# A change to a kernel

A Trainium2 kernel in raw Bass. Each change is traced through the code before it is run; then its result is given, and at the end why.

## The inputs

From the reference program:

~~~python
D_MODEL = 1024
BATCH = 1
SEQ = 512
DEPTH = 2
CHUNK = 64
D_MIX = D_MODEL
GDN_HEADS = 4
GDN_HEAD_DIM = 128
GDN_WIDTH = GDN_HEADS * GDN_HEAD_DIM
GDN_CONV = 4
CONV_WIDTH = D_MIX - GDN_WIDTH
CONV_KERNEL = 31
D_FF = 2816
NORM_EPS = 1e-6
Q0 = 0
K0 = Q0 + GDN_WIDTH
V0 = K0 + GDN_WIDTH
Z0 = V0 + GDN_WIDTH
A0 = Z0 + GDN_WIDTH
B0 = A0 + GDN_HEADS
G0 = B0 + GDN_HEADS
IN_COLS = G0 + 2 * CONV_WIDTH
kernel_name = "hybrid_gdn_conformer_conv_macaron"
_drawn_inputs = setup_inputs
def setup_inputs(seed: int = 0) -> dict:
    key = jax.random.key(seed)
    ks = jax.random.split(key, 24)
    L, D = DEPTH, D_MODEL
    nrm = lambda k, s, fan: jax.random.normal(k, s, jnp.float32) * (fan ** -0.5)
    gain = lambda k, s: 1.0 + 0.05 * jax.random.normal(k, s, jnp.float32)
    dt = jnp.exp(jax.random.uniform(ks[9], (L, GDN_HEADS), jnp.float32, math.log(1e-3), math.log(1e-1)))
    return {
        "x": jax.random.normal(ks[0], (BATCH, SEQ, D), jnp.float32),
        "ffn1_norm_pre": gain(ks[1], (L, D)),
        "ffn1_w_in": nrm(ks[2], (L, D, 2 * D_FF), D),
        "ffn1_w_out": nrm(ks[3], (L, D_FF, D), D_FF),
        "ffn1_norm_post": gain(ks[4], (L, D)),
        "mix_norm_pre": gain(ks[5], (L, D)),
        "mix_w_in": nrm(ks[6], (L, D, IN_COLS), D),
        "gdn_conv_w": nrm(ks[7], (L, GDN_CONV, 3 * GDN_WIDTH), GDN_CONV),
        "gdn_a_log": jnp.log(jax.random.uniform(ks[8], (L, GDN_HEADS), jnp.float32, 1.0, 16.0)),
        "gdn_dt_bias": dt + jnp.log(-jnp.expm1(-dt)),
        "gdn_out_norm": gain(ks[10], (L, GDN_HEAD_DIM)),
        "cm_dw_w": nrm(ks[11], (L, CONV_KERNEL, CONV_WIDTH), CONV_KERNEL),
        "cm_dw_b": 0.02 * jax.random.normal(ks[12], (L, CONV_WIDTH), jnp.float32),
        "cm_ln_g": gain(ks[13], (L, CONV_WIDTH)),
        "cm_ln_b": 0.02 * jax.random.normal(ks[14], (L, CONV_WIDTH), jnp.float32),
        "mix_w_out": nrm(ks[15], (L, D_MIX, D), D_MIX),
        "mix_norm_post": gain(ks[16], (L, D)),
        "ffn2_norm_pre": gain(ks[17], (L, D)),
        "ffn2_w_in": nrm(ks[18], (L, D, 2 * D_FF), D),
        "ffn2_w_out": nrm(ks[19], (L, D_FF, D), D_FF),
        "ffn2_norm_post": gain(ks[20], (L, D)),
        "block_norm": gain(ks[21], (L, D)),
    }
def setup_inputs(seed=0):
    import zlib
    import numpy as np
    out = dict(_drawn_inputs(seed))
    spreads = {}
    factors = {'cm_ln_b': 3.093}
    for name, (base, spread) in spreads.items():
        noise = np.random.default_rng([zlib.crc32(name.encode()), seed]).standard_normal(out[name].shape)
        drawn = base * np.exp(spread * noise) if base else spread * noise
        out[name] = __import__('jax').numpy.asarray(drawn.astype(out[name].dtype))
    for name, factor in factors.items():
        out[name] = (out[name] * factor).astype(out[name].dtype)
    return out
~~~

## The kernel

This version passes the check below. Parts that the changes do not touch are left out, as marked.

~~~python
from contextlib import ExitStack
import concourse.bass as bass
from concourse import mybir
F32 = mybir.dt.float32
F32R = mybir.dt.float32r
BF16 = mybir.dt.bfloat16
ALU = mybir.AluOpType
ACT = mybir.ActivationFunctionType
AX_X = mybir.AxisListType.X
P = 128
SLOTS = 4
EPS = 1e-6
class Steps:
    def __init__(self, eng, sem):
        self.eng, self.sem, self.n = eng, sem, 0
    def done(self, ins):
        self.n += 1
        ins.then_inc(self.sem, 1)
        return self.n
    def need(self, n):
        self.eng.wait_ge(self.sem, n)
    def link(self, ins):
        self.need(self.done(ins))
def trunk_kernel(nc, x, ffn1_norm_pre, ffn1_w_in, ffn1_w_out, ffn1_norm_post, mix_norm_pre, mix_w_in,
# ... lines 25 to 27 left out
    L, D = ffn1_norm_pre.shape
    T = x.shape[1]
    FF = ffn1_w_out.shape[1]
    H = gdn_a_log.shape[1]
    DH = gdn_out_norm.shape[1]
    GW = H * DH
    GTAPS, CTAPS = gdn_conv_w.shape[1], cm_dw_w.shape[1]
    CW = cm_dw_w.shape[2]
    KD = D // P
    KF = FF // P
    NC = T // P
    CT = CW // P
    assert (KD, KF, NC, H, CT, DH, T) == (8, 22, 4, 4, 4, P, 512)
    K0, V0, Z0, A0 = GW, 2 * GW, 3 * GW, 4 * GW
    G0 = A0 + 2 * H
# ... lines 43 to 53 left out
    GAINS = [ffn1_norm_pre, ffn1_norm_post, mix_norm_pre, mix_norm_post, ffn2_norm_pre, ffn2_norm_post,
             block_norm]
    G_F1PRE, G_F1POST, G_MPRE, G_MPOST, G_F2PRE, G_F2POST, G_BLOCK = range(0, 7 * KD, KD)
    C_QKV = 7 * KD
    C_DWB = C_QKV + GTAPS * 3 * H
    C_LNG, C_LNB, C_OUT = C_DWB + CT, C_DWB + 2 * CT, C_DWB + 3 * CT
# ... lines 60 to 67 left out
        return nc.alloc_sbuf_tensor_at(name, shape, dt, offset=base + offset)
# ... lines 69 to 99 left out
    kdec = at("kdec", [P, H, NC, P], F32, o_h + 8192)
# ... lines 101 to 107 left out
    ksq = at("ksq", [P, 2 * H, T], F32, o_h + 49664)
# ... lines 109 to 112 left out
    GN = ["ab", "xa", "na", "lnv", "g", "eb", "beta", "egc", "egl", "dgl", "ekd", "bk", "kd", "rq8", "ss",
          "rq", "rk", "oss", "orr"]
    gt = {}
    for n, name in enumerate(GN):
        w = 32
        gt[name] = at("gate_" + name, [P, w], F32, o_gate + 128 * n)
# ... lines 119 to 122 left out
    Dm = at("Dm", [P, H, NC, P], F32, o_xh + 16384)
# ... lines 124 to 141 left out
    def const(name, shape, dt=F32, size=4):
        n = size
        for s in shape[1:]:
            n *= s
        t = at(name, shape, dt, co[0])
# ... lines 147 to 149 left out
    ones = const("ones", [P, P])
# ... lines 151 to 154 left out
    call = const("call", [P, L, NCONST])
    cur = const("cur", [P, NCONST])
    hcall = const("hcall", [P, L, 2, H])
    hcur = const("hcur", [P, 2, H])
    wabr = const("wabr", [P, L, KD, 2 * H])
# ... lines 160 to 165 left out
    eps = const("eps", [P, 1])
    YB = 4
    crows = at("crows", [P, L, 2, P], F32, o_h + NC * D * 4)
    assert base + co[0] <= nc.sbuf_usable_end, (base + co[0], nc.sbuf_usable_end)
    ctx = ExitStack()
    with ctx:
        def psum(name, shape):
            return ctx.enter_context(nc.psum_tensor(name, shape, F32))
        res = psum("res", [P, 4, T])
        stat = psum("stat", [P, T])
        bc = psum("bc", [P, T])
        pq = psum("pq", [P, 2, T])
        turned = [pq[:, 0, :], pq[:, 1, :], bc[:, :], stat[:, :]]
        def sem(name):
            return ctx.enter_context(nc.semaphore(name))
        raw_full = [sem(f"raw_full{i}") for i in range(SLOTS)]
        hi_full, lo_full, unit_done = sem("hi_full"), sem("lo_full"), sem("unit_done")
        s_load, s_rows, s_heads = sem("s_load"), sem("s_rows"), sem("s_heads")
        s_mask, s_seed, s_cc, s_seedv = sem("s_mask"), sem("s_seed"), sem("s_cc"), sem("s_seedv")
        s_seedg, blk_done = sem("s_seedg"), sem("blk_done")
        s_xturn, s_cturn, s_negA = sem("s_xturn"), sem("s_cturn"), sem("s_negA")
        x_turned, xn_ready, upd_ready = sem("x_turned"), sem("xn_ready"), sem("upd_ready")
        x_ready, xh_ready, xs_ready = sem("x_ready"), sem("xh_ready"), sem("xs_ready")
        cur_ready = sem("cur_ready")
        sq_ready, xsum, ysum = sem("sq_ready"), sem("xsum"), sem("ysum")
        ssq_full, root_ready, diag_ready, bc_full = sem("ssq_full"), sem("root_ready"), sem("diag_ready"), sem("bc_full")
        rs_ready = sem("rs_ready")
        gate_scaled, pair_free, silu_done, h_ready = sem("gate_scaled"), sem("pair_free"), sem("silu_done"), sem("h_ready")
        y_done = sem("y_done")
        dve_step, pair_step = sem("dve_step"), sem("pair_step")
        mix_free = sem("mix_free")
        sig_ready, cv_ready, act_kvqz, gate_hi = sem("sig_ready"), sem("cv_ready"), sem("act_kvqz"), sem("gate_hi")
# ... lines 198 to 204 stand in the diff
            sem(n) for n in ("ab_full", "na_ready", "ln_ready", "g_ready", "gc_full", "egc_ready", "dgl_ready",
                             "ekd_ready")]
        l2_sq, l2_full, l2_root = sem("l2_sq"), sem("l2_full"), sem("l2_root")
        lsum = sem("lsum")
        w_ready, e_full, d_exp, d_ready = sem("w_ready"), sem("e_full"), sem("d_exp"), sem("d_ready")
        job_full, vt_free, kt_free, kb_free, b_free, qk_free = [
            sem(n) for n in ("job_full", "vt_free", "kt_free", "kb_free", "b_free", "qk_free")]
        u1_ready, t1_full, t_ready, p_full, pm_ready, q_full, t_upd, tt_full, u_upd = [
            sem(n) for n in ("u1_ready", "t1_full", "t_ready", "p_full", "pm_ready", "q_full", "t_upd", "tt_full",
                             "u_upd")]
        ks_full, xd_ready, vn_full, vn_ready, o_full, o_free, su_full, s_ready = [
            sem(n) for n in ("ks_full", "xd_ready", "vn_full", "vn_ready", "o_full", "o_free", "su_full", "s_ready")]
        osq_ready, oss_ready, oroot, on_ready, ot_full, gm_ready, gh_ready = [
            sem(n) for n in ("osq_ready", "oss_ready", "oroot", "on_ready", "ot_full", "gm_ready", "gh_ready")]
        y_turn, y_copied, s_out = sem("y_turn"), sem("y_copied"), sem("s_out")
        NXR = 3 * KD
        NXQ, NYQ = 4 * (KD - 1), 3 * (KD - 1)
        ffn_w = [(ffn1_w_in, ffn1_w_out), (ffn2_w_in, ffn2_w_out)]
        block = ctx.enter_context(nc.Block())
        @block.sync
# ... lines 225 to 244 stand in the diff
            with sp.Fori(0, L) as l:
                def ffn(f):
                    w_in = ffn_w[f][0].rearrange("l (k p) c -> l p k c", p=P)
                    w_out = ffn_w[f][1].rearrange("l (k p) c -> l p k c", p=P)
                    with sp.Fori(0, KF // 2) as i:
                        for q in range(2):
# ... lines 251 to 254 left out
                    with sp.Fori(0, KD // 4) as i:
                        for q in range(4):
                            for part, (k0, nk) in enumerate(OUT_PARTS):
# ... lines 258 to 261 left out
                w_mix = mix_w_in.rearrange("l (k p) c -> l p k c", p=P)
                with sp.Fori(0, CT // 2) as i:
                    for q in range(4):
                        col = i * (2 * P) + (G0 + (q // 2) * P + (q % 2) * CW)
                        load(i * 4 + (MBASE + q), q, w_mix[l, :, :, bass.ds(col, P)], l)
                for n0, col0, step in ((2 * CT, K0, V0 - K0), (2 * CT + 2 * H, 0, Z0)):
                    with sp.Fori(0, 2) as i:
# ... lines 269 to 271 left out
                with sp.Fori(0, KD // 4) as i:
# ... lines 273 to 275 left out
            for c in range(NC):
                sp.wait_ge(y_copied, 2 * (c + 1))
                sp.dma_start(out[0, c * P:(c + 1) * P, :], xin[:, c, :]).then_inc(s_out, 16)
            sp.wait_ge(s_out, 16 * NC)
        @block.gpsimd
        def _(pool):
            pool.memset(ident[:], 0.0).then_inc(s_seed, 1)
            pool.memset(ones[:], 1.0).then_inc(s_seed, 1)
            pool.memset(eps[:], EPS).then_inc(s_seed, 1)
# ... lines 285 to 288 left out
            pool.affine_select(out=upper[:], in_=ones[:], compare_op=ALU.is_ge, fill=0.0, base=0,
                               pattern=[[1, P]], channel_multiplier=-1).then_inc(s_mask, 1)
            pool.affine_select(out=lowst[:], in_=ones[:], compare_op=ALU.is_ge, fill=0.0, base=-1,
                               pattern=[[-1, P]], channel_multiplier=1).then_inc(s_mask, 1)
            for n, s in enumerate(LEVELS[1:]):
# ... lines 294 to 315 left out
            with pool.Fori(0, L) as l:
# ... lines 317 to 333 left out
                    low(n, n, 8, l)
                ffn(0)
                residual(0, l)
                with pool.Fori(0, MIX_IN_U // 4) as i:
                    for q in range(4):
                        low(i * 4 + (MBASE + SLOTS + q), q, 8, l)
# ... lines 340 to 345 stand in the diff
                    off = 0 if src is u else PADC
                    for t in range(1, CT):
                        n = rnd * (CT - 1) + t
                        if rnd == 1:
                            pool.wait_ge(usq_ready, l * CT + t + 1)
                            if t == 1:
                                pool.wait_ge(usum_full, l + 1)
                        if t == 1:
                            ins = pool.tensor_tensor(lacc[:], src[:, 0, off:off + T], src[:, 1, off:off + T], ALU.add)
                        else:
                            pool.wait_ge(lsum, l * 2 * (CT - 1) + n - 1)
                            ins = pool.tensor_tensor(lacc[:], lacc[:], src[:, t, off:off + T], ALU.add)
                        ins.then_inc(lsum, 1)
# ... lines 359 to 367 left out
        def _(pe):
# ... lines 369 to 371 left out
            for k in range(KD):
                if k >= 4:
                    pe.wait_ge(x_turned, k - 3)
                for c in range(NC):
                    mm = pe.transpose(res[:, k % 4, c * P:(c + 1) * P], xin[:, c, k * P:(k + 1) * P], ident[:])
                mm.then_inc(s_xturn, 1)
            pe.wait_ge(s_rows, 16 * 13 * L)
            for l in range(L):
                for which, n in ((0, ROWS_A), (1, ROWS_B)):
                    pe.transpose(pq[:, 0, (2 * l + which) * P:(2 * l + which) * P + n], crows[0:n, l, which, :],
                                 ident[0:n, 0:n]).then_inc(s_cturn, 1)
            def tile(bank, slot, j, hi, lo, first, last):
                pe.matmul(res[:, bank, :], wh[:, slot, j, :], hi, start=first, stop=False)
                pe.matmul(res[:, bank, :], wh[:, slot, j, :], lo, start=False, stop=False)
                return pe.matmul(res[:, bank, :], wl[:, slot, j, :], hi, start=False, stop=last)
            def token_sums(src):
                for c in range(NC):
                    mm = pe.matmul(stat[:, c:c + 1], src[:, c * P:(c + 1) * P], ones[:, 0:1], start=True, stop=True)
# ... lines 390 to 396 left out
            def spread(q, l):
                pe.wait_ge(diag_ready, l * NST + q + 1)
                pe.matmul(bc[:, :], ones[:], diag[:].rearrange("p c t -> p (c t)"), start=True,
# ... lines 400 to 421 left out
            def ffn(f, l):
# ... lines 423 to 429 left out
                with pe.Fori(0, KD // 4) as i:
                    for q in range(4):
# ... lines 432 to 434 left out
                        for part, (k0, nk) in enumerate(OUT_PARTS):
# ... lines 436 to 447 left out
            with pe.Fori(0, L) as l:
# ... lines 449 to 457 left out
                for k in range(KD):
                    for n, (w_, x_) in enumerate(((wabh, xh), (wabh, xl), (wabl, xh))):
# ... lines 460 to 468 left out
                mixer_units(MIX_IN_U // 4 - 1, MIX_IN_U // 4)
                pe.wait_ge(g_ready, l + 1)
                pe.matmul(stat[:, 96:112], upper[:], gt["g"][:, 0:16], start=True, stop=True)
                pe.matmul(stat[:, 112:128], ones[:], gt["g"][:, 0:16], start=True, stop=True).then_inc(gc_full, 1)
                pe.wait_ge(mix_free, l * MIX_IN_U + MIX_IN_U)
                for h in range(H):
# ... lines 475 to 485 stand in the diff
                    for c in range(NC):
                        mm = pe.transpose(res[:, h, c * P:(c + 1) * P], vT[:, h, c * P:(c + 1) * P], ident[:])
                    mm.then_inc(job_full, 1)
                for h in range(H):
                    pe.wait_ge(vt_free, l * H + h + 1)
                    for c in range(NC):
                        mm = pe.transpose(res[:, h, c * P:(c + 1) * P], kT[:, h, c * P:(c + 1) * P], ident[:])
# ... lines 493 to 501 stand in the diff
                        s = slice(c * P, (c + 1) * P)
                        mm = pe.matmul(res[:, h, s], kT[:, h, s], kbT[:, h, s], start=True, stop=True)
                    mm.then_inc(job_full, 1)
                for h in range(H):
                    pe.wait_ge(b_free, l * H + h + 1)
                    for c in range(NC):
                        s = slice(c * P, (c + 1) * P)
                        mm = pe.matmul(res[:, h, s], kT[:, h, s], qT[:, h, s], start=True, stop=True)
                    mm.then_inc(job_full, 1)
                for h in range(H):
                    pe.wait_ge(u1_ready, l * H + h + 1)
                    pe.wait_ge(qk_free, l * H + h + 1)
                    for c in range(NC):
                        mm = pe.transpose(res[:, h, c * P:(c + 1) * P], Um[:, h, c, :], ident[:])
                    mm.then_inc(t1_full, 1)
                for n, s in enumerate(LEVELS[1:]):
                    for g in range(2):
# ... lines 519 to 522 left out
                        for j in range(8):
                            h, c = 2 * g + j // 4, j % 4
                            even = Tm[:, h, c, :].rearrange("p (b two e) -> p b two e", two=2, e=s)[:, :, 0, :]
                            mm = pe.matmul(pq[:, g, j * 64:(j + 1) * 64].rearrange("p (b e) -> p b e", e=s),
                                           Bm[:, h, c, :], even, start=True, stop=True)
                        mm.then_inc(p_full, 1)
                    for g in range(2):
                        pe.wait_ge(pm_ready, l * 12 + 2 * n + g + 1)
                        for j in range(8):
                            h, c = 2 * g + j // 4, j % 4
                            mm = pe.matmul(pq[:, g, j * 64:(j + 1) * 64], Um[:, h, c, :], pm[:, 4 * h + c, :],
# ... lines 534 to 539 left out
                    for g in range(2):
                        pe.wait_ge(t_upd, l * 12 + 2 * n + g + 1)
                        for j in range(8):
                            h, c = 2 * g + j // 4, j % 4
                            mm = pe.transpose(res[:, h, c * P:(c + 1) * P], Tm[:, h, c, :], ident[:])
                        mm.then_inc(tt_full, 1)
                    if n == 4:
                        pe.wait_ge(mu_ready, l + 1)
                        pe.matmul(bc[:, :], ones[:], ldiag[:].rearrange("p c t -> p (c t)"), start=True,
# ... lines 549 to 551 left out
                for c in range(NC):
                    s = slice(c * P, (c + 1) * P)
                    if c > 0:
                        pe.wait_ge(s_ready, l * NC + c)
                        for h in range(H):
                            mm = pe.matmul(pq[:, 0, h * P:(h + 1) * P], kbT[:, h, s], St[:, h, :], start=True,
# ... lines 558 to 560 left out
                    for h in range(H):
                        mm = pe.matmul(pq[:, 1, h * P:(h + 1) * P], Um[:, h, c, :], Xd[:, h, :], start=True,
                                       stop=True)
                    mm.then_inc(vn_full, 1)
                    if c > 0:
                        pe.wait_ge(o_free, l * NC + c)
                        for h in range(H):
                            pe.matmul(res[:, 2, h * P:(h + 1) * P], qT[:, h, s], St[:, h, :], start=True, stop=True)
                    pe.wait_ge(vn_ready, l * NC + c + 1)
                    for h in range(H):
                        mm = pe.matmul(res[:, 0, h * P:(h + 1) * P], kdec[:, h, c, :], vn[:, h, :], start=True,
                                       stop=True)
                    mm.then_inc(su_full, 1)
                    for h in range(H):
                        mm = pe.matmul(res[:, 3, h * P:(h + 1) * P], QK[:, h, c, :], vn[:, h, :], start=True,
# ... lines 576 to 580 left out
                    if c == 2:
                        pe.wait_ge(udiag, l + 1)
                        pe.matmul(bc[:, :], ones[:], ldiag[:].rearrange("p c t -> p (c t)"), start=True,
# ... lines 584 to 613 left out
            pe.wait_ge(xn_ready, (L + 1) * KD)
            for c in range(NC):
                for half in range(2):
# ... lines 617 to 619 left out
                    for k in range(4):
                        mm = pe.transpose(res[:, n % 4, k * P:(k + 1) * P], xt[:, half * 4 + k, c * P:(c + 1) * P],
# ... lines 622 to 624 left out
        def _(act):
            def high(n, slot, nk, l):
                act.wait_ge(raw_full[slot], l * (16 * PER_SLOT) + _slot_count(n, slot))
                act.wait_ge(unit_done, l * UNITS + n + 1)
                act.activation(wh[:, slot, 0:nk, :], raw[:, slot, 0:nk, :], ACT.Copy).then_inc(hi_full, 1)
            def _slot_count(n, slot):
                return (n - slot) * (16 // SLOTS) + 16
            def root(q, l, ss, dst, scale):
                act.wait_ge(ssq_full, l * NST + q + 1)
                act.activation(dst, ss, ACT.Sqrt, bias=eps[:, 0:1], scale=scale).then_inc(root_ready, 1)
            def inputs(stage, gain, l):
                for k in range(KD):
# ... lines 637 to 642 left out
                    act.activation(xh[:, k, :], xt[:, k, :], ACT.Copy,
                                   scale=cur[:, gain + k:gain + k + 1]).then_inc(xh_ready, 1)
# ... lines 645 to 649 left out
            def row_out(q, n, l):
                act.wait_ge(bc_full, l * NST + q + 2)
                act.activation(rs[:], bc[:, :], ACT.Copy).then_inc(rs_ready, 1)
            def y_tile(bank, m, gain, scale, stage, l):
                if m > 2:
                    act.wait_ge(ysum, l * NYQ + (stage * (KD - 1) + m - 2))
                act.activation(sqr[:, m % 2, :] if m else acc[:], res[:, bank, :], ACT.Square).then_inc(sq_ready, 1)
                act.activation(yg[:, m, :], res[:, bank, :], ACT.Copy,
                               scale=cur[:, gain + m:gain + m + 1]).then_inc(y_done, 1)
            def ffn(f, l):
# ... lines 660 to 681 left out
                        if v < 3 * KD:
                            high(u0 + IN_U + v, v % SLOTS, OUT_PARTS[v % 3][1], l)
                        elif f == 0 and v < 3 * KD + 3:
                            high(u0 + IN_U + v, v % SLOTS, 8, l)
                    act.wait_ge(unit_done, l * UNITS + (u0 + IN_U + 3 * m + 3 + SLOTS))
                    y_tile(m % 4, m, gain, 1.0, stage, l)
# ... lines 688 to 693 stand in the diff
            for l in range(L):
                act.activation(hcall[:, l, 0, :], hcall[:, l, 0, :], ACT.Exp).then_inc(s_negA, 1)
            with act.Fori(0, L) as l:
                for n in range(SLOTS):
                    high(n, n, 8, l)
                ffn(0, l)
# ... lines 700 to 703 left out
                for r in range(MIX_IN_U):
# ... lines 705 to 710 left out
                    elif r < 2 * CT + 3 * H:
# ... lines 712 to 715 left out
                        if n // H != 1:
                            act.wait_ge(act_kvqz, l * 4 * H + n + 1)
                            act.activation(ksq[:, n if n < H else n - H, :], dst, ACT.Square).then_inc(l2_sq, 1)
# ... lines 719 to 722 left out
                    if r == 2 * CT + 3 * H:
                        act.wait_ge(na_ready, l + 1)
                        act.activation(gt["na"][:, 0:16], gt["na"][:, 0:16], ACT.Exp).then_inc(ln_ready, 1)
                        act.wait_ge(ln_ready, l * 2 + 1)
                        act.activation(gt["eb"][:, 0:16], gt["eb"][:, 0:16], ACT.Exp)
                        act.activation(gt["lnv"][:, 0:16], gt["na"][:, 0:16], ACT.Ln, bias=1.0).then_inc(ln_ready, 1)
                act.wait_ge(gc_full, l + 1)
                act.activation(gt["egc"][:, 0:16], stat[:, 96:112], ACT.Exp)
                act.activation(gt["egl"][:, 0:16], stat[:, 112:128], ACT.Exp).then_inc(egc_ready, 1)
                act.wait_ge(dgl_ready, l + 1)
                act.activation(gt["ekd"][:, 0:16], gt["dgl"][:, 0:16], ACT.Exp).then_inc(ekd_ready, 1)
                for h in range(H):
# ... lines 735 to 745 stand in the diff
                for h in range(H):
                    act.wait_ge(t1_full, l * H + h + 1)
                    act.activation(Tm[:, h], res[:, h, :].rearrange("p (c t) -> p c t", c=NC),
                                   ACT.Copy).then_inc(t_ready, 1)
                for n in range(6):
                    for g in range(2):
                        act.wait_ge(tt_full, l * 12 + 2 * n + g + 1)
                        act.activation(Um[:, 2 * g:2 * g + 2].rearrange("p h c t -> p h (c t)"),
                                       res[:, 2 * g:2 * g + 2, :], ACT.Copy).then_inc(u_upd, 1)
                for c in range(NC):
                    act.wait_ge(vn_full, l * NC + c + 1)
                    act.activation(vn[:].rearrange("p h e -> p (h e)"), pq[:, 1, :], ACT.Copy).then_inc(vn_ready, 1)
# ... lines 758 to 761 left out
                    if c == 1:
                        act.wait_ge(vsum_full, l + 1)
                        act.activation(rsq[:], stat[:, 0:NC], ACT.Sqrt, bias=eps[:, 0:1],
                                       scale=1.0 / CW).then_inc(uroot, 1)
                for t in range(CT):
                    act.wait_ge(un_ready, l * CT + t + 1)
                    act.activation(u[:, t, :], u[:, t, :], ACT.Silu, bias=cur[:, C_LNB + t:C_LNB + t + 1],
                                   scale=cur[:, C_LNG + t:C_LNG + t + 1]).then_inc(us_ready, 1)
                for t in range(CT):
                    act.wait_ge(us_ready, l * CT + t + 1)
                    act.activation(ch[:, H + t, :], u[:, t, :], ACT.Copy).then_inc(uh_ready, 1)
# ... lines 773 to 777 left out
                act.activation(gt["orr"][:, 0:16], gt["oss"][:, 0:16], ACT.Sqrt, bias=eps[:, 0:1],
                               scale=1.0 / DH).then_inc(oroot, 1)
                for h in range(H):
                    act.wait_ge(gh_ready, l * H + h + 1)
                    act.activation(ch[:, h, :], Wm[:, h % 2].rearrange("p c t -> p (c t)"),
                                   ACT.Copy).then_inc(gate_hi, 1)
# ... lines 784 to 796 left out
            for n in range(0, 2 * NC, 2):
                act.wait_ge(y_turn, n + 1)
                act.activation(xin[:, n // 2, 0:T], res[:, n % 4, :], ACT.Copy).then_inc(y_copied, 1)
                act.wait_ge(y_turn, n + 2)
                act.activation(xin[:, n // 2, T:2 * T], res[:, (n + 1) % 4, :], ACT.Copy).then_inc(y_copied, 1)
        @block.vector
        def _(dve):
            st = Steps(dve, dve_step)
            dve.memset(bc[:, :], 1.0).then_inc(s_seedv, 1)
            dve.memset(gblk[:], 1.0).then_inc(s_seedg, 1)
            for k in range(KD):
                dve.wait_ge(s_xturn, k + 1)
                dve.tensor_copy(xt[:, k, :], res[:, k % 4, :]).then_inc(x_turned, 1)
            dve.wait_ge(s_mask, 3 + 2 * 6)
            for l in range(L):
                for which, (n, at0) in enumerate(((ROWS_A, 0), (ROWS_B, ROWS_A))):
                    dve.wait_ge(s_cturn, 2 * L)
                    c0 = (2 * l + which) * P
                    dve.tensor_copy(call[:, l, at0:at0 + n], pq[:, 0, c0:c0 + n]).then_inc(s_cc, 1)
            for l in range(L):
                dve.wait_ge(s_negA, l + 1)
                dve.tensor_scalar(hcall[:, l, 0, :], hcall[:, l, 0, :], -1.0, None, ALU.mult).then_inc(s_cc, 1)
            for l in range(L):
                for g in (G_F1POST, G_F2POST):
                    dve.wait_ge(s_cc, 3 * L)
                    dve.tensor_scalar(call[:, l, g:g + KD], call[:, l, g:g + KD], 0.5, None,
                                      ALU.mult).then_inc(s_cc, 1)
            dve.wait_ge(s_cc, 5 * L)
            dve.wait_ge(x_turned, KD)
            dve.wait_ge(s_seedg, 1)
            def row(q, l, col):
                dve.wait_ge(root_ready, l * NST + q + 1)
                st.link(dve.reciprocal(col[:], rsq[:]))
                dve.tensor_tensor(diag[:], ident[:].unsqueeze(1).broadcast_to([P, NC, P]),
                                  col[:].unsqueeze(2).broadcast_to([P, NC, P]), ALU.mult).then_inc(diag_ready, 1)
# ... lines 832 to 858 left out
            def ffn(f, l):
                row([0, 4][f], l, rcol)
                with dve.Fori(0, KF // 2) as i:
# ... lines 862 to 864 left out
                    for q in range(2):
                        n = i * 4 + (UBASE[f] + 2 * q + SLOTS)
                        dve.wait_ge(unit_done, l * UNITS + n + 1)
                        dve.tensor_tensor(gs[:, q, :], res[:, 2 * q, :], rs[:], ALU.mult).then_inc(gate_scaled, 1)
                        dve.wait_ge(unit_done, l * UNITS + n + 2)
                        dve.tensor_tensor(us[:, q, :], res[:, 2 * q + 1, :], rs[:], ALU.mult).then_inc(pair_free, 1)
                        dve.wait_ge(pair_free, l * NP + i * 2 + (f * KF + q + 1))
                        dve.wait_ge(silu_done, l * NP + i * 2 + (f * KF + q + 1))
                        ps.link(dve.tensor_tensor(hf[:], gs[:, q, :], us[:, q, :], ALU.mult))
                        ps.link(dve.tensor_scalar(hh[:, i * 2 + q, :], hf[:], 1.0, None, ALU.mult))
# ... lines 875 to 878 left out
            with dve.Fori(0, L) as l:
                dve.sem_clear(dve_step)
                st.n = 0
                dve.tensor_copy(wabh[:], wabr[:, l]).then_inc(wab_ready, 1)
                dve.wait_ge(wab_ready, l * 2 + 1)
                dve.tensor_tensor(wabl[:], wabr[:, l], wabh[:].bitcast(F32), ALU.subtract).then_inc(wab_ready, 1)
                dve.tensor_copy(hcur[:], hcall[:, l]).then_inc(cur_ready, 1)
# ... lines 886 to 900 left out
                st.link(dve.memset(pre[:, 0:PADG], 0.0))
                dve.wait_ge(rs_ready, l * 3 + 2)
                st.link(dve.memset(glu[:, :, 0:PADC], 0.0))
                next_tap, tap_mark = [0] * CT, [0] * CT
                def conv_taps(n, tiles=CT):
                    for _ in range(n):
                        t = min(range(tiles), key=lambda t: next_tap[t])
                        k = next_tap[t]
                        if k == CTAPS:
                            return
                        next_tap[t] += 1
                        w = cur[:, C_DW + k * CT + t:C_DW + k * CT + t + 1]
                        src = glu[:, t, k:k + T]
                        if k == 0:
                            ins = dve.tensor_scalar(u[:, t, :], src, w, cur[:, C_DWB + t:C_DWB + t + 1], ALU.mult,
                                                    ALU.add)
                        else:
                            st.need(tap_mark[t])
                            ins = dve.scalar_tensor_tensor(u[:, t, :], src, w, u[:, t, :], ALU.mult, ALU.add)
                        tap_mark[t] = st.done(ins)
                def hc(name):
                    return gt[name][:, 0:16].rearrange("p (h c) -> p h c", h=H)
                def gates_in():
                    dve.wait_ge(ab_full, l + 1)
                    st.link(dve.tensor_tensor(gt["ab"][:].rearrange("p (c j) -> p c j", c=NC),
                                              stat[:, 64:96].rearrange("p (c j) -> p c j", c=NC),
                                              rmix[:].unsqueeze(2).broadcast_to([P, NC, 2 * H]), ALU.mult))
                    abv = gt["ab"][:].rearrange("p (c j) -> p j c", c=NC)
                    st.link(dve.tensor_tensor(hc("xa"), abv[:, 0:H, :],
                                              hcur[:, 1, :].unsqueeze(2).broadcast_to([P, H, NC]), ALU.add))
                    st.link(dve.tensor_scalar(hc("eb"), abv[:, H:2 * H, :], -1.0, 87.0, ALU.mult, ALU.min))
                    dve.scalar_tensor_tensor(gt["na"][:, 0:16], gt["xa"][:, 0:16], -1.0, gt["xa"][:, 0:16], ALU.mult,
                                             ALU.min).then_inc(na_ready, 1)
                def gates_out():
                    dve.wait_ge(ln_ready, l * 2 + 2)
                    st.link(dve.scalar_tensor_tensor(gt["g"][:, 0:16], gt["xa"][:, 0:16], 0.0, gt["lnv"][:, 0:16],
                                                     ALU.max, ALU.add))
                    dve.tensor_tensor(hc("g"), hc("g"), hcur[:, 0, :].unsqueeze(2).broadcast_to([P, H, NC]),
                                      ALU.mult).then_inc(g_ready, 1)
                    st.link(dve.tensor_scalar(gt["eb"][:, 0:16], gt["eb"][:, 0:16], 1.0, None, ALU.add))
                    st.link(dve.reciprocal(gt["beta"][:, 0:16], gt["eb"][:, 0:16]))
                def per_token(name, h):
                    return gt[name][:, h * NC:(h + 1) * NC].unsqueeze(2).broadcast_to([P, NC, P])
                def decay_steps(h):
# ... lines 945 to 950 left out
                    dve.tensor_tensor(Wm[:, h % 2], upper[:].unsqueeze(1).broadcast_to([P, NC, P]),
                                      per_token("g", h), ALU.mult).then_inc(w_ready, 1)
                for r in range(MIX_IN_U):
                    bank = r % 4
                    dve.wait_ge(unit_done, l * UNITS + (MBASE + r + 1 + SLOTS))
                    if r < 2 * CT:
                        if r % 2 == 0:
                            dve.tensor_tensor(ga[:], res[:, bank, :], rs[:], ALU.mult).then_inc(mix_free, 1)
                        else:
                            t = r // 2
                            dve.tensor_tensor(gb[:], res[:, bank, :], rs[:], ALU.mult).then_inc(mix_free, 1)
                            dve.wait_ge(mix_free, l * MIX_IN_U + r + 1)
# ... lines 963 to 969 stand in the diff
                            dve.wait_ge(abT_full, l + 1)
                            dve.tensor_copy(abT[:], bc[0:2 * H, :]).then_inc(abT_ready, 1)
                        if n:
                            dve.wait_ge(cv_ready, l * 3 * H + n)
                        dve.tensor_tensor(pre[:, PADG:], res[:, bank, :], rs[:], ALU.mult).then_inc(mix_free, 1)
                        dve.wait_ge(mix_free, l * MIX_IN_U + r + 1)
                        which = (1, 2, 0)[n // H]
                        if n >= 2:
                            dve.wait_ge(act_kvqz, l * 4 * H + n - 1)
                        for k in range(GTAPS):
                            w = cur[:, C_QKV + k * 3 * H + which * H + n % H:C_QKV + k * 3 * H + which * H + n % H + 1]
                            src = pre[:, k:k + T]
                            if k == 0:
                                mark = st.done(dve.tensor_scalar(cacc[:, n % 2, :], src, w, None, ALU.mult))
                            else:
                                conv_taps(1)
                                st.need(mark)
                                ins = dve.scalar_tensor_tensor(cacc[:, n % 2, :], src, w, cacc[:, n % 2, :],
                                                               ALU.mult, ALU.add)
                                if k < GTAPS - 1:
                                    mark = st.done(ins)
                                else:
                                    ins.then_inc(cv_ready, 1)
                    else:
                        n = r - 2 * CT - 3 * H
                        dve.tensor_tensor(zT[:, n, :], res[:, bank, :], rs[:], ALU.mult).then_inc(mix_free, 1)
                        dve.wait_ge(mix_free, l * MIX_IN_U + r + 1)
                        if n == 0:
                            gates_in()
                        if n == 1:
                            gates_out()
# ... lines 1001 to 1007 stand in the diff
                                  ALU.subtract).then_inc(dgl_ready, 1)
# ... lines 1009 to 1020 stand in the diff
                    dve.wait_ge(job_full, l * 5 * H + h + 1)
# ... lines 1022 to 1034 stand in the diff
                for h in range(H):
                    m = ident[:].rearrange("p (b two) -> p b two", two=2)[:, :, 0].unsqueeze(1).broadcast_to([P, NC, 64])
                    st.link(dve.tensor_tensor(pm[:, 4 * h:4 * h + 4, :],
                                              Bm[:, h].rearrange("p c (b two) -> p c b two", two=2)[:, :, :, 1], m,
                                              ALU.mult))
                    dve.wait_ge(ui_ready, l * H + h + 1)
                    odd = Um[:, h].rearrange("p c (b two) -> p c b two", two=2)[:, :, :, 1]
                    dve.tensor_tensor(odd, odd, pm[:, 4 * h:4 * h + 4, :], ALU.subtract).then_inc(u1_ready, 1)
# ... lines 1043 to 1048 stand in the diff
                        dve.wait_ge(p_full, l * 12 + 2 * n + g + 1)
                        dve.tensor_tensor(pm[:, 8 * g:8 * g + 8, :], pq[:, g, :].rearrange("p (j e) -> p j e", j=8),
                                          lmask[:, n, :].unsqueeze(1).broadcast_to([P, 8, 64]),
                                          ALU.mult).then_inc(pm_ready, 1)
                        conv_taps(2)
                    if n == 5:
                        dve.wait_ge(mubc_full, l + 1)
                        for t in range(CT):
                            dve.tensor_tensor(u[:, t, :], u[:, t, :], bc[:, :], ALU.subtract).then_inc(uc_ready, 1)
                    if n == 4:
                        dve.wait_ge(usum_full, l + 1)
                        st.link(dve.tensor_scalar(rcol[:], stat[:, 0:NC], 1.0 / CW, None, ALU.mult))
                        dve.tensor_tensor(ldiag[:], ident[:].unsqueeze(1).broadcast_to([P, NC, P]),
                                          rcol[:].unsqueeze(2).broadcast_to([P, NC, P]), ALU.mult).then_inc(mu_ready, 1)
                    for g in range(2):
# ... lines 1064 to 1066 left out
                        dve.tensor_tensor(even, even, pq[:, g, :].rearrange("p (b e) -> p b e", e=s),
                                          ALU.subtract).then_inc(t_upd, 1)
                        conv_taps(2)
                    if n == 3:
                        conv_taps(CT * CTAPS)
                        for t in range(CT):
                            st.need(tap_mark[t])
                        dve.sem_inc(u_ready, 1)
                def per_head(name, c, n=P):
                    return gt[name][:, 0:16].rearrange("p (h c) -> p h c", h=H)[:, :, c:c + 1].broadcast_to([P, H, P])
                def four(ap):
                    return ap.rearrange("p (h e) -> p h e", h=H)
                for c in range(NC):
# ... lines 1080 to 1082 left out
                    else:
                        dve.wait_ge(ks_full, l * (NC - 1) + c)
                        dve.wait_ge(vn_full, l * NC + c)
                        st.link(dve.tensor_tensor(Xd[:], four(pq[:, 0, :]), per_head("egc", c), ALU.mult))
                        dve.tensor_tensor(Xd[:], vb[:, :, c, :], Xd[:], ALU.subtract).then_inc(xd_ready, 1)
                        mark = st.done(dve.tensor_tensor(sd[:], St[:], per_head("egl", c), ALU.mult))
                        if c == 2:
                            dve.wait_ge(uroot, l + 1)
                            st.link(dve.reciprocal(rcol[:], rsq[:]))
                            dve.tensor_tensor(ldiag[:], ident[:].unsqueeze(1).broadcast_to([P, NC, P]),
                                              rcol[:].unsqueeze(2).broadcast_to([P, NC, P]),
# ... lines 1094 to 1100 left out
                    if c == 0:
                        dve.tensor_copy(St[:], four(res[:, 0, :])).then_inc(s_ready, 1)
                    else:
                        st.need(mark)
                        dve.tensor_tensor(St[:], sd[:], four(res[:, 0, :]), ALU.add).then_inc(s_ready, 1)
                    dve.wait_ge(o_full, l * NC + c + 1)
                    if c == 0:
                        dve.tensor_tensor(on[:, :, c, :], four(res[:, 3, :]), per_head("rq8", c),
                                          ALU.mult).then_inc(o_free, 1)
                    else:
                        st.link(dve.tensor_tensor(oq[:], four(res[:, 2, :]), per_head("egc", c), ALU.mult))
                        st.link(dve.tensor_tensor(oq[:], oq[:], four(res[:, 3, :]), ALU.add))
                        dve.tensor_tensor(on[:, :, c, :], oq[:], per_head("rq8", c), ALU.mult).then_inc(o_free, 1)
# ... lines 1114 to 1118 left out
                for h in range(H):
                    dve.wait_ge(osq_ready, l * H + h + 1)
                    dve.tensor_reduce(gt["oss"][:, h * NC:(h + 1) * NC],
# ... lines 1122 to 1124 left out
                st.link(dve.reciprocal(gt["oss"][:, 0:16], gt["orr"][:, 0:16]))
                for h in range(H):
                    dve.tensor_tensor(on[:, h], on[:, h], per_token("oss", h), ALU.mult).then_inc(on_ready, 1)
# ... lines 1128 to 1131 left out
                for h in range(H):
# ... lines 1133 to 1138 left out
                    dve.scalar_tensor_tensor(gf, turned[h], cur[:, C_OUT:C_OUT + 1], zT[:, h, :], ALU.mult,
# ... lines 1140 to 1154 left out
            dve.wait_ge(bc_full, L * NST + 1)
            for k in range(KD):
                block_scale(k, L)
# ... lines 1158 to 1176 left out
~~~

## The check

Each version is built for the chip and then run in the instruction-level simulator with its race detector on. The run must end, and the outputs must be finite and agree with the reference within bounds. A version can fail by a data race, a semaphore race, a deadlock, NaN or inf, wrong values, a read of memory that it has not written, or a refusal by the build. The simulator fills memory that was never written with NaN and refuses most reads of bytes that still belong to an earlier tile.

## Change 1, to the kernel above

~~~diff
--- before.py
+++ after.py
@@ -198,7 +198,8 @@
         u_ready, usum_full, mu_ready, mubc_full, uc_ready, usq_ready, vsum_full, uroot, udiag, uvbc_full, un_ready = [
             sem(n) for n in ("u_ready", "usum_full", "mu_ready", "mubc_full", "uc_ready", "usq_ready", "vsum_full",
                              "uroot", "udiag", "uvbc_full", "un_ready")]
-        ui_ready = sem("ui_ready")
+        ui_ready, rk_ready, kd_ready, kdec_ready, d_masked = [
+            sem(n) for n in ("ui_ready", "rk_ready", "kd_ready", "kdec_ready", "d_masked")]
         us_ready, uh_ready, cmix_ready = sem("us_ready"), sem("uh_ready"), sem("cmix_ready")
         wab_ready, abT_full, abT_ready = sem("wab_ready"), sem("abT_full"), sem("abT_ready")
         ab_full, na_ready, ln_ready, g_ready, gc_full, egc_ready, dgl_ready, ekd_ready = [
@@ -225,20 +226,6 @@
         def _(sp):
             for c in range(NC):
                 sp.dma_start(xin[:, c, :], x[0, c * P:(c + 1) * P, :]).then_inc(s_load, 16)
-            for l in range(L):
-                rows = [(0, G_ * KD, g[l].rearrange("(r p) -> r p", p=P)) for G_, g in enumerate(GAINS)]
-                rows += [(0, C_QKV, gdn_conv_w[l].rearrange("k (r p) -> (k r) p", p=P)),
-                         (0, C_DWB, cm_dw_b[l].rearrange("(r p) -> r p", p=P)),
-                         (0, C_LNG, cm_ln_g[l].rearrange("(r p) -> r p", p=P)),
-                         (0, C_LNB, cm_ln_b[l].rearrange("(r p) -> r p", p=P)),
-                         (0, C_OUT, gdn_out_norm[l].rearrange("(r p) -> r p", p=P)),
-                         (1, 0, cm_dw_w[l].rearrange("k (r p) -> (k r) p", p=P))]
-                for which, r0, src in rows:
-                    sp.dma_start(crows[r0:r0 + src.shape[0], l, which, :], src).then_inc(s_rows, 16)
-                sp.dma_start(hcall[:, l, 0, :], gdn_a_log[l:l + 1, :].broadcast_to([P, H])).then_inc(s_heads, 16)
-                sp.dma_start(hcall[:, l, 1, :], gdn_dt_bias[l:l + 1, :].broadcast_to([P, H])).then_inc(s_heads, 16)
-                sp.dma_start(wabr[:, l, :, :],
-                             mix_w_in[l].rearrange("(k p) c -> p k c", p=P)[:, :, A0:G0]).then_inc(s_heads, 16)
             def load(n, slot, src, l):
                 sp.wait_ge(lo_full, l * UNITS + n + 1)
                 sp.dma_start(raw[:, slot, 0:src.shape[1], :], src).then_inc(raw_full[slot], 16)
@@ -340,6 +327,12 @@
                 for h in range(H):
                     pool.wait_ge(d_exp, l * H + h + 1)
                     pool.tensor_tensor(Dm[:, h], Dm[:, h], upper[:].unsqueeze(1).broadcast_to([P, NC, P]),
+                                       ALU.mult).then_inc(d_masked, 1)
+                pool.wait_ge(rk_ready, l + 1)
+                for h in range(H):
+                    pool.wait_ge(d_masked, l * H + h + 1)
+                    pool.tensor_tensor(Dm[:, h], Dm[:, h],
+                                       gt["rk"][:, h * NC:(h + 1) * NC].unsqueeze(2).broadcast_to([P, NC, P]),
                                        ALU.mult).then_inc(d_ready, 1)
                 pool.wait_ge(u_ready, l + 1)
                 for rnd, src in enumerate((u, glu)):
@@ -475,11 +468,14 @@
                     pe.wait_ge(w_ready, l * H + h + 1)
                     pe.matmul(res[:, h, :], lowst[:], Wm[:, h % 2].rearrange("p c t -> p (c t)"), start=True,
                               stop=True).then_inc(e_full, 1)
+                def norms(n):
+                    for c in range(NC):
+                        mm = pe.matmul(pq[:, n // H, n * NC + c:n * NC + c + 1], ksq[:, n, c * P:(c + 1) * P],
+                                       ones[:, 0:1], start=True, stop=True)
+                    return mm
                 pe.wait_ge(l2_sq, l * 2 * H + 2 * H)
-                for n in range(2 * H):
-                    for c in range(NC):
-                        mm = pe.matmul(pq[:, 0, n * NC + c:n * NC + c + 1], ksq[:, n, c * P:(c + 1) * P],
-                                       ones[:, 0:1], start=True, stop=True)
+                for h in range(H):
+                    mm = norms(h)
                 mm.then_inc(l2_full, 1)
                 for h in range(H):
                     pe.wait_ge(d_exp, l * H + h + 1)
@@ -493,9 +489,12 @@
                     mm.then_inc(job_full, 1)
                 for h in range(H):
                     pe.wait_ge(kt_free, l * H + h + 1)
+                    pe.wait_ge(kdec_ready, l * H + h + 1)
                     for c in range(NC):
                         mm = pe.transpose(res[:, h, c * P:(c + 1) * P], Um[:, h, c, :], ident[:])
                     mm.then_inc(job_full, 1)
+                    mm = norms(H + h)
+                mm.then_inc(l2_full, 1)
                 for h in range(H):
                     pe.wait_ge(kb_free, l * H + h + 1)
                     for c in range(NC):
@@ -688,6 +687,20 @@
                 if f == 0:
                     high(u0 + FFN_U + 3, 3, 8, l)
                 root([1, 5][f], l, stat[:, 0:NC], rsq[:], 1.0 / D)
+            for l in range(L):
+                rows = [(0, G_ * KD, g[l].rearrange("(r p) -> r p", p=P)) for G_, g in enumerate(GAINS)]
+                rows += [(0, C_QKV, gdn_conv_w[l].rearrange("k (r p) -> (k r) p", p=P)),
+                         (0, C_DWB, cm_dw_b[l].rearrange("(r p) -> r p", p=P)),
+                         (0, C_LNG, cm_ln_g[l].rearrange("(r p) -> r p", p=P)),
+                         (0, C_LNB, cm_ln_b[l].rearrange("(r p) -> r p", p=P)),
+                         (0, C_OUT, gdn_out_norm[l].rearrange("(r p) -> r p", p=P)),
+                         (1, 0, cm_dw_w[l].rearrange("k (r p) -> (k r) p", p=P))]
+                for which, r0, src in rows:
+                    act.dma_start(crows[r0:r0 + src.shape[0], l, which, :], src).then_inc(s_rows, 16)
+                act.dma_start(hcall[:, l, 0, :], gdn_a_log[l:l + 1, :].broadcast_to([P, H])).then_inc(s_heads, 16)
+                act.dma_start(hcall[:, l, 1, :], gdn_dt_bias[l:l + 1, :].broadcast_to([P, H])).then_inc(s_heads, 16)
+                act.dma_start(wabr[:, l, :, :],
+                             mix_w_in[l].rearrange("(k p) c -> p k c", p=P)[:, :, A0:G0]).then_inc(s_heads, 16)
             act.sem_inc(y_done, YB)
             act.wait_ge(s_mask, 3)
             act.wait_ge(s_heads, 16 * 3 * L)
@@ -735,11 +748,21 @@
                     act.wait_ge(e_full, l * H + h + 1)
                     act.activation(Dm[:, h], res[:, h, :].rearrange("p (c t) -> p c t", c=NC),
                                    ACT.Exp).then_inc(d_exp, 1)
-                act.wait_ge(l2_full, l + 1)
-                act.activation(gt["ss"][:, 0:32], pq[:, 0, 0:32], ACT.Sqrt, bias=eps[:, 0:1]).then_inc(l2_root, 1)
+                act.wait_ge(l2_full, l * 2 + 1)
+                act.activation(gt["ss"][:, 0:16], pq[:, 0, 0:16], ACT.Sqrt, bias=eps[:, 0:1]).then_inc(l2_root, 1)
+                act.wait_ge(kd_ready, l + 1)
+                for h in range(H):
+                    act.wait_ge(kt_free, l * H + h + 1)
+                    for c in range(NC):
+                        n = h * NC + c
+                        ins = act.activation(kdec[:, h, c, :], res[:, h, c * P:(c + 1) * P], ACT.Copy,
+                                             scale=gt["kd"][:, n:n + 1])
+                    ins.then_inc(kdec_ready, 1)
                 for h in range(H):
                     act.wait_ge(job_full, l * 5 * H + 2 * H + h + 1)
                     act.activation(kbT[:, h, :], res[:, h, :], ACT.Copy).then_inc(kb_free, 1)
+                act.wait_ge(l2_full, l * 2 + 2)
+                act.activation(gt["ss"][:, 16:32], pq[:, 1, 16:32], ACT.Sqrt, bias=eps[:, 0:1]).then_inc(l2_root, 1)
                 for h in range(H):
                     act.activation(Um[:, h], ident[:].unsqueeze(1).broadcast_to([P, NC, P]),
                                    ACT.Copy).then_inc(ui_ready, 1)
@@ -963,7 +986,7 @@
                             dve.wait_ge(sig_ready, l * CT + t + 1)
                             st.link(dve.tensor_tensor(glu[:, t, PADC:], ga[:], gb[:], ALU.mult))
                         if r >= 4:
-                            conv_taps((6, 4)[r % 2], (r + 1) // 2)
+                            conv_taps((7, 4)[r % 2], (r + 1) // 2)
                     elif r < 2 * CT + 3 * H:
                         n = r - 2 * CT
                         if n == 8:
@@ -1001,7 +1024,7 @@
                         if n == H - 1:
                             for h in range(2):
                                 decay_steps(h)
-                        conv_taps(7 if n < H - 1 else 2)
+                        conv_taps((7, 6, 4, 2)[n])
                 dve.wait_ge(egc_ready, l + 1)
                 st.link(dve.tensor_copy(gt["dgl"][:, 16:32], stat[:, 96:112]))
                 dve.tensor_tensor(gt["dgl"][:, 0:16], stat[:, 112:128], gt["dgl"][:, 16:32],
@@ -1009,12 +1032,13 @@
                 for h in range(2, H):
                     decay_steps(h)
                 conv_taps(9)
-                dve.wait_ge(l2_root, l + 1)
-                st.link(dve.reciprocal(gt["rk"][:, 0:32], gt["ss"][:, 0:32]))
-                dve.tensor_tensor(gt["bk"][:, 0:16], gt["rk"][:, 0:16], gt["beta"][:, 0:16], ALU.mult)
-                dve.tensor_scalar(gt["rq8"][:, 0:16], gt["rk"][:, 16:32], float(DH) ** -0.5, None, ALU.mult)
+                dve.wait_ge(l2_root, l * 2 + 1)
+                dve.reciprocal(gt["rk"][:, 0:16], gt["ss"][:, 0:16]).then_inc(rk_ready, 1)
+                dve.wait_ge(rk_ready, l + 1)
                 dve.wait_ge(ekd_ready, l + 1)
-                st.link(dve.tensor_tensor(gt["kd"][:, 0:16], gt["rk"][:, 0:16], gt["ekd"][:, 0:16], ALU.mult))
+                dve.tensor_tensor(gt["kd"][:, 0:16], gt["rk"][:, 0:16], gt["ekd"][:, 0:16],
+                                  ALU.mult).then_inc(kd_ready, 1)
+                st.link(dve.tensor_tensor(gt["bk"][:, 0:16], gt["rk"][:, 0:16], gt["beta"][:, 0:16], ALU.mult))
                 def heads(bank):
                     return res[:, bank, :].rearrange("p (c e) -> p c e", c=NC)
                 for h in range(H):
@@ -1022,13 +1046,9 @@
                     dve.tensor_tensor(vb[:, h], heads(h), per_token("beta", h), ALU.mult).then_inc(vt_free, 1)
                 for h in range(H):
                     dve.wait_ge(job_full, l * 5 * H + H + h + 1)
-                    dve.tensor_tensor(kdec[:, h], heads(h), per_token("kd", h), ALU.mult)
                     dve.tensor_tensor(Um[:, h], heads(h), per_token("bk", h), ALU.mult).then_inc(kt_free, 1)
                 for h in range(H):
                     dve.wait_ge(d_ready, l * H + h + 1)
-                    mark = st.done(dve.tensor_tensor(Dm[:, h], Dm[:, h], per_token("rk", h), ALU.mult))
-                st.need(mark)
-                for h in range(H):
                     dve.wait_ge(job_full, l * 5 * H + 3 * H + h + 1)
                     dve.tensor_tensor(Bm[:, h], heads(h), Dm[:, h], ALU.mult).then_inc(b_free, 1)
                 dve.wait_ge(b_free, l * H + H)
@@ -1043,6 +1063,9 @@
                 for h in range(H):
                     dve.wait_ge(job_full, l * 5 * H + 4 * H + h + 1)
                     dve.tensor_tensor(QK[:, h], heads(h), Dm[:, h], ALU.mult).then_inc(qk_free, 1)
+                dve.wait_ge(l2_root, l * 2 + 2)
+                st.link(dve.reciprocal(gt["rk"][:, 16:32], gt["ss"][:, 16:32]))
+                st.link(dve.tensor_scalar(gt["rq8"][:, 0:16], gt["rk"][:, 16:32], float(DH) ** -0.5, None, ALU.mult))
                 conv_taps(4)
                 for n, s in enumerate(LEVELS[1:]):
                     for g in range(2):
~~~

### Trace

1. Hunks, in diff order.
 - `ui_ready` line: four more semaphores, `rk_ready, kd_ready, kdec_ready, d_masked`.
 - sync: the `rows` DMAs into `crows`, `hcall`, `wabr` (semaphores `s_rows`, `s_heads`) leave.
 - gpsimd: the mask of `Dm` now raises `d_masked`; a second product by `gt["rk"]` raises `d_ready`.
 - tensor: `norms(n)` is split. n=0..3 goes to `pq` bank 0, columns 0..15; n=4..7 goes to `pq` bank 1, columns 16..31, between `Um` transposes. `l2_full` rises twice per layer, and a `kdec_ready` wait is added.
 - scalar: it receives the DMAs, two half roots into `gt["ss"]`, and `kdec` from `res`.
 - vector: `conv_taps` counts change; `rk` is computed in halves; the `kdec` write and the `Dm` product leave; `rq8` moves behind `QK`.

2. Moved DMAs. Do the totals still hold? Per layer there are 7 gains plus 6 others, 13 rows, matching `pe.wait_ge(s_rows, 16 * 13 * L)`. The three others match `act.wait_ge(s_heads, 16 * 3 * L)`, which follows on the same queue. Both waits ask for the full total, so partial DMA increments cannot satisfy them early. `hcall` is then read by the Exp that raises `s_negA`, and the vector engine waits on `s_negA` before `hcall` and before the layer loop that reads `wabr`. The Trainium skill's DMA page treats a plain DMA from ACT as hardware-generated, just as one from SP, and these neither cast nor accumulate. No wait precedes them on either engine, so nothing can stall. The `raw` loads on sync do not depend on them.

3. `Dm` on gpsimd. For l=0, h=0: wait `d_exp` 1, mask, `d_masked`=1, and so on to 4. Then `rk_ready` 1, wait `d_masked` 1, multiply, `d_ready`=1; last trip `d_masked` 4, `d_ready`=4. For l=1 the waits are 5..8 and `rk_ready` 2. All operands are SBUF, which GpSimd needs. The slice `h*NC:(h+1)*NC` is the one `per_token("rk", h)` gave. `Bm` waits `d_ready` before reading `Dm`, and `QK` follows on the same engine, so both still see the masked and scaled `Dm`. Could layer 1's `rk` write overtake the pool's layer 0 read? The vector engine waited on layer 0's `d_ready` 4 first, so no.

4. Norms and the root. In layer 0 the PE waits `l2_sq` 8, writes columns 0..15 of bank 0, and `l2_full`=1. Scalar waits `l * 2 + 1` = 1 and reads `pq[:, 0, 0:16]`. The second batch has n//H = 1 and columns n*4+c = 16..31 of bank 1, and `l2_full`=2; scalar reads `pq[:, 1, 16:32]` after 2. For l=1 the waits are 3 and 4. `l2_root` takes the same values. n<H is k, since the squares use index n there and n-H for the third group, q; hence `rk[0:16]` is k and `[16:32]` is q, as before.
 Does the second batch collide with the first root's read? It writes bank 1 while scalar reads bank 0, so not. All these matmuls have `start=True` and none accumulates, so clearing bits over the bank does no harm.

5. Who overwrites bank 1 next? The level products write `pq[:, g, ...]`. Their own waits are partly left out, but the PE first waits `u1_ready`, which the vector engine raises after `ui_ready`. Scalar raises `ui_ready` behind the second root. The PSUM page calls ScalarE's queue strict FIFO and has updates fire on completion, so the root has read bank 1 by then. The earlier users, `turned[1]` and the previous layer's `vn`, are consumed before the layer's end, and this layer's input chain lies between.

6. Later reading of `ksq[:, 4:8]`. It now happens after the `vb`, `Um` and `kdec` writes and beside `kbT`. Does any of them share its bytes? `ksq` spans o_h+49664 to o_h+66048 (8*512*4 = 16384). `kdec` spans o_h+8192 to 16384 (4*4*128*4 = 8192). `Dm` is in the o_xh region. The offsets of `vb`, `Um` and `kbT` are left out, so this remains a residual risk. `Tm`, `Bm` and `QK` are written only after jobs the PE issues behind the norms, so those are safe wherever they lie.

7. `kdec` on scalar. `act.wait_ge(kd_ready, l + 1)` covers `gt["kd"]`, raised by the vector product after `rk_ready` and `ekd_ready`. Then for each h: `kt_free` h+1, four Copies of `res[:, h, c*P:(c+1)*P]` scaled by column h*4+c. First column 0, middle h=2,c=1 column 9, last 15; the per-token form used the same columns. A `[P,1]` scale on Copy and a PSUM source are legal for ScalarE.
 Do scalar and vector read one bank together? `kt_free` comes from the vector engine's only remaining read of bank h, so scalar starts after it. The PE rewrites bank h only after `pe.wait_ge(kdec_ready, l * H + h + 1)`. The state matmul reads `kdec` after `vn_ready`, and the PE has already seen `kdec_ready` 4.
 Reuse of `kd` in layer 1: `kdec_ready`, PE `job_full`, the vector engine's wait close it.

8. Cycle check. Scalar: `d_exp` x4, root 1, wait `kd_ready`. Vector: `l2_root` 1, `rk`, `kd`, `vb` on jobs 1..4. The PE gave root 1 before the `vT` jobs, which need only `d_exp`. Then `kT` jobs need `vt_free`; vector gives `kt_free`; scalar gives `kdec_ready`; PE runs `Um` jobs and norms, `l2_full` 2; scalar copies `kbT`, `kb_free`, root 2. The PE raises `l2_full` 2 before waiting `kb_free`, so there is no cycle. Pool needs only `d_exp` and `rk_ready`, both earlier than `d_ready`'s use. Vector waits `l2_root` 2 after `QK`, by which time root 2 is behind `ui_ready`, already passed.

9. Vector data order. `rk` is raised and waited on before `kd` and `bk`; `bk` is linked before `Um`. `rk[16:32]` and `rq8` are both linked before the chunk loop reads `rq8`. The `mark` and its `st.need(mark)` go together, so no stale count remains.

10. Taps. r=4 takes 7 over tiles 0,1 (`(r + 1) // 2` = 2), r=5 takes 4 over 3, r=6 takes 7 over 3, r=7 takes 4 over 4. Tile t is linked at r=2t+1, so each is present. The tuple `(7, 6, 4, 2)` is indexed n=0..3. Taps before the drain: 22+36+19+9+4+32 = 122 of 124, and `conv_taps(CT * CTAPS)` at n==3 takes the other two before `u_ready`.

11. Weighing. No certain fault is found. The riskiest new access is scalar's read of `res[:, h]` for `kdec`, closed by `kt_free` before it and `kdec_ready` behind it. The remaining doubt is an unseen alias of `ksq` with `vb`, `Um` or `kbT`. The forecast is a pass.

Verdict before the run: it passes the check (chance of passing: 86 in 100).

### Result

The version passed the check.

## Why change 1 passed

A near version failed with a data race:

~~~text
PsumBankConflict: PSUM bank conflict (core 0): Activation READ(res) and the earlier DVE READ(res) both use PSUM bank 0, partitions 0-31, and nothing orders them: the earlier instruction is DVE instruction #374 and engine Activation is only synchronized with DVE instructions through #370.
Prior Instruction I-6858 : DVE TensorTensor wait:S[job_full]>=R[DVE_tmp_6855] out=[dt.float32@Um_105_set:[[2048, 128], [1, 512]]] in=[dt.float32@res_set:[[2048, 128], [1, 512]], dt.float32@gate_bk_91_set:[[32, 128], [1, 4], [0, 128]]] op=AluOpType.mult  update:S[kt_free]++1
[cut]
~~~

From that version to this one:

~~~diff
--- before.py
+++ after.py
@@ -753,5 +753,5 @@
                 act.wait_ge(kd_ready, l + 1)
                 for h in range(H):
-                    act.wait_ge(job_full, l * 5 * H + H + h + 1)
+                    act.wait_ge(kt_free, l * H + h + 1)
                     for c in range(NC):
                         n = h * NC + c
~~~

The easiest place to break is the new ScalarE read of `res[:, h, c * P:(c + 1) * P]` for `kdec`. VectorE reads the same transposed keys from the same bank for `Um`, after `job_full` at `l * 5 * H + H + h + 1`. In the passing version ScalarE waits `act.wait_ge(kt_free, l * H + h + 1)`. `kt_free` is raised by that `Um` product, so the two reads of bank h follow each other. On the far side `pe.wait_ge(kdec_ready, l * H + h + 1)` stops the PE refilling the bank before ScalarE has finished.

The near version waited for the same `job_full` count as VectorE. Nothing then ordered ScalarE's read against VectorE's, and the message names the pair: Activation READ(res) against the `Um` product I-6858, DVE #374, on bank 0, with Activation synchronized only through #370. The `update:S[kt_free]++1` in that line is the increment the passing version waits for.

The deciding rule is in the message and agrees with the Trainium skill's PSUM page: two engines may not touch one bank and quadrant at once, two reads included. The page reports `PSUM_COLLISION` and mostly wrong data for such reads on trn2. The near version was not run on a chip.

The trace in hindsight. The forecast was right. Step 7 decided it, asking whether scalar and vector read one bank together and closing it with `kt_free` and `kdec_ready`.

Step 7's "only remaining read of bank h" is false: VectorE reads bank h for `vb`, `Um`, `Bm` and `QK`; only the `Um` read takes the transposed keys. Step 4's "while scalar reads bank 0" is false: `norms(H + h)` follows the `kdec_ready` wait, which ScalarE can meet only after its first root. Step 6's "after the `vb`, `Um` and `kdec` writes" holds in full only for `vb`: `norms(H + h)` follows the `Um` and `kdec` writes through head h, and those of later heads may run beside it. Step 8's "root 2 is behind `ui_ready`" has the order backwards, since ScalarE raises `ui_ready` behind root 2, and its "The PE gave root 1" should name `l2_full`, because ScalarE computes the root; its conclusion stands.

Recounting gives 13 row loads, columns 9 and 15, and 122 taps of 124, as the trace has them. Step 6 rested on left-out offsets; the pass settles that alias doubt for the simulator only. Step 5 rested partly on left-out waits.

To carry over. When part of a PSUM bank's evacuation moves to a second engine, check that its wait is on the first reader's completion and not on the producer's semaphore, and that the next writer waits for the last reader.
